# Chunked RWKV recurrence phase: ordering of the tensor engine's PSUM writes and `wv` reads against the copies that drain the transposed values

A Trainium2 kernel in raw Bass, reviewed for correctness before it was run.

## The reference

~~~python
import jax, jax.numpy as jnp
from jax import lax
import numpy as np
D_MODEL = 1024
BATCH = 1
SEQ = 512
DEPTH = 1
DEC_BATCH = 8
DEC_SEQ = 1
PAST_LEN = 4096
PAGE_SIZE = 128
CHUNK = 128
A_HEADS = 8
A_HEAD_DIM = D_MODEL // A_HEADS
A_WIDTH = A_HEADS * A_HEAD_DIM
B_HEAD_DIM = 64
B_HEADS = D_MODEL // B_HEAD_DIM
B_WIDTH = B_HEADS * B_HEAD_DIM
W_LORA = 64
A_LORA = 64
G_LORA = 128
SHIFT_WIDTH = 3 * B_WIDTH + W_LORA + A_LORA + G_LORA
OFF_U = 0
OFF_V = A_WIDTH
OFF_SHIFT = 2 * A_WIDTH
OFF_GATE_A = OFF_SHIFT + SHIFT_WIDTH
OFF_GATE_B = OFF_GATE_A + D_MODEL
IN_COLS = OFF_GATE_B + D_MODEL
N_GROUPS = 4
EXPERTS_PER_GROUP = 8
N_EXPERTS = N_GROUPS * EXPERTS_PER_GROUP
TOP_K = 2
D_EXPERT = 256
RMS_EPS = 1e-6
LN_EPS = 1e-5
GN_EPS = 64e-5
kernel_name = 'hybrid_sgu_rwkv7_hmoe_step'
def rms_norm(x, g):
    xf = x.astype(jnp.float32)
    y = xf * lax.rsqrt(jnp.mean(xf * xf, axis=-1, keepdims=True) + RMS_EPS)
    return (y * g.astype(jnp.float32)).astype(x.dtype)
def head_norm(x, w, b, eps):
    xf = x.astype(jnp.float32)
    mu = jnp.mean(xf, axis=-1, keepdims=True)
    xc = xf - mu
    var = jnp.mean(xc * xc, axis=-1, keepdims=True)
    y = xc * lax.rsqrt(var + eps) * w.astype(jnp.float32) + b.astype(jnp.float32)
    return y.astype(x.dtype)
def spatial_gating(v, w_s, b_s):
    bsz, t_len = v.shape[0], v.shape[1]
    n_chunks = -(-t_len // CHUNK)
    pad = n_chunks * CHUNK - t_len
    vp = jnp.pad(v, ((0, 0), (0, pad), (0, 0), (0, 0))).reshape(bsz, n_chunks, CHUNK, A_HEADS, A_HEAD_DIM)
    causal = jnp.tril(jnp.ones((CHUNK, CHUNK), dtype=bool))
    w_c = jnp.where(causal[None], w_s, 0.0)
    s = jnp.einsum('hts,bcshn->bcthn', w_c, vp) + jnp.transpose(b_s)[None, None, :, :, None]
    return s.reshape(bsz, n_chunks * CHUNK, A_HEADS, A_HEAD_DIM)[:, :t_len]
def wkv7_scan(s0, r, w, k, v, a, b):
    def step(s, inp):
        r_t, w_t, k_t, v_t, a_t, b_t = inp
        sa = jnp.einsum('bhij,bhj->bhi', s, a_t)
        s = s * w_t[:, :, None, :] + sa[..., :, None] * b_t[..., None, :] + v_t[..., :, None] * k_t[..., None, :]
        y = jnp.einsum('bhij,bhj->bhi', s, r_t)
        return s, y
    xs = (jnp.moveaxis(r, 1, 0), jnp.moveaxis(w, 1, 0), jnp.moveaxis(k, 1, 0),
          jnp.moveaxis(v, 1, 0), jnp.moveaxis(a, 1, 0), jnp.moveaxis(b, 1, 0))
    s_last, ys = lax.scan(step, s0, xs)
    return jnp.moveaxis(ys, 0, 1), s_last
def token_mixers(xn, wkv0, shift0, w_in, sgu_ln_w, sgu_ln_b, sgu_w_s, sgu_b, rwkv_mu,
                 w_lora_up, w_bias, a_lora_up, a_bias, g_lora_up, k_k, k_a, r_k,
                 lnx_w, lnx_b, proj_a, proj_b, w_out):
    bsz, t_len = xn.shape[0], xn.shape[1]
    f32 = jnp.float32
    proj = jnp.einsum('btd,dc->btc', xn, w_in)
    u = jax.nn.gelu(proj[..., OFF_U:OFF_V])
    v = jax.nn.gelu(proj[..., OFF_V:OFF_SHIFT]).reshape(bsz, t_len, A_HEADS, A_HEAD_DIM)
    cols = proj[..., OFF_SHIFT:OFF_GATE_A]
    gate_a = jax.nn.sigmoid(proj[..., OFF_GATE_A:OFF_GATE_B])
    gate_b = jax.nn.sigmoid(proj[..., OFF_GATE_B:IN_COLS])
    v_n = head_norm(v, sgu_ln_w, sgu_ln_b, LN_EPS)
    y_a = u * spatial_gating(v_n, sgu_w_s, sgu_b).reshape(bsz, t_len, A_WIDTH)
    prev = jnp.concatenate([shift0[:, None, :].astype(cols.dtype), cols[:, :-1]], axis=1)
    xs = cols + (prev - cols) * rwkv_mu
    o = 3 * B_WIDTH
    r = xs[..., 0:B_WIDTH]
    k = xs[..., B_WIDTH:2 * B_WIDTH]
    vb = xs[..., 2 * B_WIDTH:o]
    w_d = xs[..., o:o + W_LORA]
    a_d = xs[..., o + W_LORA:o + W_LORA + A_LORA]
    g_d = xs[..., o + W_LORA + A_LORA:SHIFT_WIDTH]
    w_log = -jax.nn.softplus(-(w_bias + jnp.tanh(w_d) @ w_lora_up)) - 0.5
    decay = jnp.exp(-jnp.exp(w_log.astype(f32)))
    a = jax.nn.sigmoid(a_bias + a_d @ a_lora_up)
    g = jax.nn.sigmoid(g_d) @ g_lora_up
    hs = (bsz, t_len, B_HEADS, B_HEAD_DIM)
    kk = (k * k_k).astype(f32).reshape(hs)
    kk = kk / jnp.maximum(jnp.sqrt(jnp.sum(kk * kk, axis=-1, keepdims=True)), 1e-12)
    k = k * (1.0 + (a - 1.0) * k_a)
    r_h = r.astype(f32).reshape(hs)
    k_h = k.astype(f32).reshape(hs)
    v_h = vb.astype(f32).reshape(hs)
    a_h = a.astype(f32).reshape(hs)
    y, wkv_new = wkv7_scan(wkv0.astype(f32), r_h, decay.reshape(hs), k_h, v_h, -kk, kk * a_h)
    y = head_norm(y, lnx_w, lnx_b, GN_EPS)
    bonus = jnp.sum(r_h * k_h * r_k.astype(f32), axis=-1, keepdims=True) * v_h
    y_b = (y + bonus).astype(xn.dtype).reshape(bsz, t_len, B_WIDTH) * g
    merged = gate_a * (y_a @ proj_a) + gate_b * (y_b @ proj_b)
    out = merged @ w_out
    return out, wkv_new.astype(wkv0.dtype), cols[:, -1], v_n
def hier_moe(x2d, router_group, router_group_bias, router_expert, router_expert_bias,
             moe_w_gate, moe_w_up, moe_w_down):
    f32 = jnp.float32
    lg = (x2d @ router_group + router_group_bias).astype(f32)
    grp = jnp.argmax(lg, axis=-1)
    p_grp = jnp.max(jax.nn.softmax(lg, axis=-1), axis=-1, keepdims=True)
    le = (x2d @ router_expert + router_expert_bias).astype(f32).reshape(-1, N_GROUPS, EXPERTS_PER_GROUP)
    le_g = jnp.einsum('tg,tge->te', jax.nn.one_hot(grp, N_GROUPS, dtype=f32), le)
    top_v, top_i = lax.top_k(le_g, TOP_K)
    weights = p_grp * jax.nn.softmax(top_v, axis=-1)
    eid = grp[:, None] * EXPERTS_PER_GROUP + top_i
    combine = jnp.sum(jax.nn.one_hot(eid, N_EXPERTS, dtype=f32) * weights[..., None], axis=1).astype(x2d.dtype)
    y = jnp.zeros_like(x2d)
    for e in range(N_EXPERTS):
        h = jax.nn.silu(x2d @ moe_w_gate[e]) * (x2d @ moe_w_up[e])
        y = y + combine[:, e:e + 1] * (h @ moe_w_down[e])
    return y
def setup_inputs(seed: int = 0) -> dict:
    key = jax.random.key(seed)
    ks = iter(jax.random.split(key, 40))
    nrm = lambda shape, scale: scale * jax.random.normal(next(ks), shape, jnp.float32)
    L = DEPTH
    decay_speed = jnp.tile(jnp.linspace(-6.5, -1.5, B_WIDTH, dtype=jnp.float32)[None], (L, 1))
    return {
        'x_prompt': nrm((BATCH, SEQ, D_MODEL), 1.0),
        'x_sample': nrm((DEC_BATCH, DEC_SEQ, D_MODEL), 1.0),
        'state_wkv': nrm((L, DEC_BATCH, B_HEADS, B_HEAD_DIM, B_HEAD_DIM), 0.5),
        'state_shift': nrm((L, DEC_BATCH, SHIFT_WIDTH), 1.0),
        'norm_mix_w': 1.0 + nrm((L, D_MODEL), 0.05),
        'w_in': nrm((L, D_MODEL, IN_COLS), D_MODEL ** -0.5),
        'sgu_ln_w': 1.0 + nrm((L, A_HEADS, A_HEAD_DIM), 0.05),
        'sgu_ln_b': nrm((L, A_HEADS, A_HEAD_DIM), 0.01),
        'sgu_w_s': nrm((L, A_HEADS, CHUNK, CHUNK), 0.5 * CHUNK ** -0.5),
        'sgu_b': 1.0 + nrm((L, A_HEADS, CHUNK), 0.05),
        'rwkv_mu': jax.random.uniform(next(ks), (L, SHIFT_WIDTH), jnp.float32),
        'w_lora_up': nrm((L, W_LORA, B_WIDTH), 0.5 * W_LORA ** -0.5),
        'w_bias': decay_speed + nrm((L, B_WIDTH), 0.1),
        'a_lora_up': nrm((L, A_LORA, B_WIDTH), 0.5 * A_LORA ** -0.5),
        'a_bias': nrm((L, B_WIDTH), 0.1),
        'g_lora_up': nrm((L, G_LORA, B_WIDTH), G_LORA ** -0.5),
        'k_k': 0.85 + nrm((L, B_WIDTH), 0.05),
        'k_a': 1.0 + nrm((L, B_WIDTH), 0.05),
        'r_k': nrm((L, B_HEADS, B_HEAD_DIM), 0.1),
        'lnx_w': 1.0 + nrm((L, B_HEADS, B_HEAD_DIM), 0.05),
        'lnx_b': nrm((L, B_HEADS, B_HEAD_DIM), 0.01),
        'proj_a': nrm((L, A_WIDTH, D_MODEL), A_WIDTH ** -0.5),
        'proj_b': nrm((L, B_WIDTH, D_MODEL), B_WIDTH ** -0.5),
        'w_out': nrm((L, D_MODEL, D_MODEL), D_MODEL ** -0.5),
        'norm_ffn_w': 1.0 + nrm((L, D_MODEL), 0.05),
        'router_group': nrm((L, D_MODEL, N_GROUPS), D_MODEL ** -0.5),
        'router_group_bias': nrm((L, N_GROUPS), 0.01),
        'router_expert': nrm((L, D_MODEL, N_EXPERTS), D_MODEL ** -0.5),
        'router_expert_bias': nrm((L, N_EXPERTS), 0.01),
        'moe_w_gate': nrm((L, N_EXPERTS, D_MODEL, D_EXPERT), D_MODEL ** -0.5),
        'moe_w_up': nrm((L, N_EXPERTS, D_MODEL, D_EXPERT), D_MODEL ** -0.5),
        'moe_w_down': nrm((L, N_EXPERTS, D_EXPERT, D_MODEL), D_EXPERT ** -0.5),
        'norm_final_w': 1.0 + nrm((D_MODEL,), 0.05),
    }
def reference(x_prompt, x_sample, state_wkv, state_shift, norm_mix_w, w_in, sgu_ln_w, sgu_ln_b,
              sgu_w_s, sgu_b, rwkv_mu, w_lora_up, w_bias, a_lora_up, a_bias, g_lora_up, k_k, k_a,
              r_k, lnx_w, lnx_b, proj_a, proj_b, w_out, norm_ffn_w, router_group, router_group_bias,
              router_expert, router_expert_bias, moe_w_gate, moe_w_up, moe_w_down, norm_final_w):
    xp, xs = x_prompt, x_sample
    bp, tp = xp.shape[0], xp.shape[1]
    n_prompt_tokens = bp * tp
    wkv_p_list, shift_p_list, wkv_s_list, shift_s_list, v_s_list = [], [], [], [], []
    for l in range(DEPTH):
        mix_w = (w_in[l], sgu_ln_w[l], sgu_ln_b[l], sgu_w_s[l], sgu_b[l], rwkv_mu[l], w_lora_up[l],
                 w_bias[l], a_lora_up[l], a_bias[l], g_lora_up[l], k_k[l], k_a[l], r_k[l],
                 lnx_w[l], lnx_b[l], proj_a[l], proj_b[l], w_out[l])
        wkv0_p = jnp.zeros((bp, B_HEADS, B_HEAD_DIM, B_HEAD_DIM), xp.dtype)
        shift0_p = jnp.zeros((bp, SHIFT_WIDTH), xp.dtype)
        out_p, wkv_p, shift_p, _ = token_mixers(rms_norm(xp, norm_mix_w[l]), wkv0_p, shift0_p, *mix_w)
        out_s, wkv_s, shift_s, v_s = token_mixers(rms_norm(xs, norm_mix_w[l]), state_wkv[l], state_shift[l], *mix_w)
        xp = xp + out_p
        xs = xs + out_s
        tokens = jnp.concatenate([rms_norm(xp, norm_ffn_w[l]).reshape(-1, D_MODEL),
                                  rms_norm(xs, norm_ffn_w[l]).reshape(-1, D_MODEL)], axis=0)
        f = hier_moe(tokens, router_group[l], router_group_bias[l], router_expert[l],
                     router_expert_bias[l], moe_w_gate[l], moe_w_up[l], moe_w_down[l])
        xp = xp + f[:n_prompt_tokens].reshape(xp.shape)
        xs = xs + f[n_prompt_tokens:].reshape(xs.shape)
        wkv_p_list.append(wkv_p)
        shift_p_list.append(shift_p)
        wkv_s_list.append(wkv_s)
        shift_s_list.append(shift_s)
        v_s_list.append(v_s)
    y_prompt = rms_norm(xp, norm_final_w)
    y_sample = rms_norm(xs, norm_final_w)
    return (y_prompt, y_sample, jnp.stack(wkv_p_list), jnp.stack(shift_p_list),
            jnp.stack(wkv_s_list), jnp.stack(shift_s_list), jnp.stack(v_s_list))
_drawn_inputs = setup_inputs
def setup_inputs(seed=0):
    import zlib
    import numpy as np
    out = dict(_drawn_inputs(seed))
    spreads = {}
    factors = {'sgu_ln_b': 5.736,
     'w_lora_up': 3.339,
     'lnx_w': 2.685,
     'lnx_b': 6.945,
     'router_group_bias': 13.921,
     'router_expert_bias': 3.963}
    for name, (base, spread) in spreads.items():
        noise = np.random.default_rng([zlib.crc32(name.encode()), seed]).standard_normal(out[name].shape)
        drawn = base * np.exp(spread * noise) if base else spread * noise
        out[name] = __import__('jax').numpy.asarray(drawn.astype(out[name].dtype))
    for name, factor in factors.items():
        out[name] = (out[name] * factor).astype(out[name].dtype)
    return out
~~~

## The kernel before

This version failed with a data race:

~~~text
PsumBankConflict: PSUM bank conflict (core 0): PE WRITE(ck_b13) and the earlier Activation READ(ck_b13) both use PSUM bank 7, partitions 64-95, and nothing orders them: the earlier instruction is Activation instruction #250 and engine PE is only synchronized with Activation instructions through #249. Two engines may not access one 2048-byte PSUM bank within the same 32-partition quadrant at the same time, reads included and whether or not their bytes overlap (here partitions 64-127 on Activation and 64-95 on PE): the bank is one single-ported RAM per partition and the hardware does not arbitrate. On trn2 the NEFF runs to completion and NRT reports TRAINIUM_NC_ERROR_TYPE_PSUM_COLLISION (NRT_EXEC_COMPLETED_WITH_ERR, code 1004), a colliding read can return corrupted data and a colliding Activation or DVE write is mostly dropped; measured for every pairing of a PE write, an Activation read or write and a DVE read or write in one block, clean across quadrants and across banks. Order the two with a semaphore wait, or put them on different banks. (neuron-cc's scheduler fences such pairs, in a pass concourse does not run; Tile serializes the accesses to each PSUM bank.)
Prior Instruction I-7235 : ACT Activation wait:S[k_tb1]>=2 out=[dt.float32@ck_wv_set+66048:[[1024, 64], [128, 4], [1, 64]]] in=[dt.float32@ck_b13_set+32768:[[512, 64], [1, 256]], 0, 1, 0] func=ActivationFunctionType.Copy  update:S[k_v_e1]++1
[cut]
~~~

Parts that the change does not touch are left out, as marked.

~~~python
import math
from collections import namedtuple
from contextlib import ExitStack
import concourse.bass as bass
from concourse import mybir
F32 = mybir.dt.float32
I32 = mybir.dt.int32
ALU = mybir.AluOpType
ACT = mybir.ActivationFunctionType
AX = mybir.AxisListType
P = 128
D = 1024
NK = D // P
TP = 512
TS = 8
T = TP + TS
TH = T // 2
NT = TP // P
HD = 64
NP = D // P
CH = 64
NC = TP // CH
G = 2
GP = NP // G
LEVELS = (2, 4, 8, 16)
BL = 32
OFF_V = D
OFF_SHIFT = 2 * D
SHIFT = 3 * D + 256
NSH = SHIFT // P
OFF_GA = OFF_SHIFT + SHIFT
OFF_GB = OFF_GA + D
NE = 32
NG = 4
EG = NE // NG
DE = 256
CAP = P // 2
SLOTS = 7
SPARE = 26 % SLOTS
DOWNS = 8
SPARE_D = NE % DOWNS
EXTRA = 2 * T // CAP
DECAY = -math.exp(-0.5)
RMS_EPS, LN_EPS, GN_EPS = 1e-6, 1e-5, 64e-5
VEC_NAMES = ("norm_mix_w", "w_bias", "a_bias", "k_k", "k_a", "r_k", "lnx_w", "lnx_b", "norm_ffn_w", "rwkv_mu")
VEC = {name: (n * NP, NSH if name == "rwkv_mu" else NP) for n, name in enumerate(VEC_NAMES)}
NVEC = (len(VEC_NAMES) - 1) * NP + NSH
NVEC_ACT = 5
SHIFT_ROWS = TS * NSH // 2
SETS = 3
RKV = (1, 0, 2)
RKV_SETS = 3 * NP // 2
GATES_AHEAD = [("gate", 0), ("gate", 1)] + [(kind, n + 2 * (kind == "gate")) for n in range(NP - 2) for kind in ("branch", "gate")] \
# ... lines 54 to 62 left out
RSQRT_STEPS = 1 + 3 * 3
ROOT_STEPS = 2 * RSQRT_STEPS
# ... lines 65 to 82 left out
def open_phase(nc):
    ctx, sems = ExitStack(), []
    def sem(name):
        sems.append(nc.alloc_semaphore(name))
# ... lines 87 to 91 left out
    return ctx, (lambda n, s, d=F32: ctx.enter_context(nc.sbuf_tensor(n, s, d))), \
        (lambda n, s, d=F32: ctx.enter_context(nc.psum_tensor(n, s, d))), sem
# ... lines 94 to 704 left out
                                         in1=at_pair(m.bonus, p), op0=ALU.mult, op1=ALU.mult)
                eng.scalar_tensor_tensor(out=at_pair(m.br, p), in0=at_pair(m.br, p), scalar=key[:, 1, p:p + 1],
                                         in1=at_pair(m.bonus, p), op0=ALU.mult, op1=ALU.mult).then_inc(s_norm_used, 1)
            def values(p):
                s = p // 2 * 3 + 2
                eng.wait_ge(s_bo, p + 1)
                mixed(s, p % 2, at_pair(m.v, p))
            def bonus(p):
                eng.wait_ge(s_mixed, 2 * (p // 2 * 3 + 2) + p % 2 + 1)
                eng.wait_ge(s_norm_used, p + 1)
                eng.wait_ge(s_bo_read, p + 1)
                eng.tensor_tensor(at_pair(m.bonus, p), ta[p % 2][:, :], at_pair(m.v, p), ALU.mult).then_inc(s_bonus, 1)
            for i in range(NP // 2):
                p, s = 2 * i, 3 * i
                if i:
                    c12(s - 1)
                    scaled(p - 2)
                    values(p - 2)
                u2(s)
                if i:
                    values(p - 1)
                    bonus(p - 2)
                    scaled(p - 1)
                u3(s)
                if i:
                    bonus(p - 1)
                c22(s)
                c21(s)
                c12(s)
                key_rows(p)
                key_rows(p + 1)
                u2(s + 1)
                keys(p)
                scanned(p)
                u3(s + 1)
                scanned(p + 1)
                c22(s + 1)
                keys(p + 1)
                c21(s + 1)
                c12(s + 1)
                received(p)
                products(p)
                u2(s + 2)
                received(p + 1)
                if i == NP // 2 - 1:
                    norms(p)
                products(p + 1)
                u3(s + 2)
                if i < NP // 2 - 1:
                    norms(p)
                c22(s + 2)
                norms(p + 1)
                if i == NP // 2 - 1:
                    scaled(p)
                c21(s + 2)
            p, s = NP - 2, RKV_SETS - 1
            c12(s)
            scaled(p + 1)
            values(p)
            bonus(p)
            values(p + 1)
            eng.wait_ge(s_ex, NP)
            eng.wait_ge(s_norm_used, NP)
            first_rows(eng, m, NP - 1, lo, s_first)
            bonus(p + 1)
def load_uv(eng, m, a, slot, h):
    for n, off in enumerate((OFF_V, 0)):
        eng.dma_start(m.w_uv[:, slot, n], w_cols(a["w_in"], slice(h * P + off, h * P + off + P))).then_inc(m.s_uv[slot], 16)
def phase_chunks(nc, m, a):
    ctx, sb, ps, sem = open_phase(nc)
    with ctx:
        pi, L, bk = m.pi, m.L, m.bk
        bkt = sb("ck_bkt", [P, NP, P])
        wv = sb("ck_wv", [P, NP, 2, HD])
        mbs = [sb(f"ck_mb{n}", [P, NP, P]) for n in range(2)]
        nb = sb("ck_nb", [P, NP, CH])
        X = sb("ck_X", [P, NP, CH])
        Z = sb("ck_Z", [P, NP, BL])
        V = sb("ck_V", [P, NP, CH])
        rh = sb("ck_rh", [P, NP, HD])
        st = sb("ck_st", [P, NP, HD])
        sh = m.lora_in[0:3 * NSH, 0:3 * P].rearrange("r (n c) -> r n c", n=3)
        sto = m.kk_flat[0:HD, 0:NP * P].rearrange("i (n c) -> i n c", c=P)
        bank = [[m.psv[:, 0], m.psv[:, 1], ps("ck_b02", [P, 512]), ps("ck_b03", [P, 512])],
                [ps(f"ck_b1{n}", [P, 512]) for n in range(4)]]
        s_step, s_zero, s_px, s_pi, s_ar, s_bk, s_fin, s_sto, s_out = \
            (sem("k_" + n) for n in ("step", "zero", "px", "pi", "ar", "bk", "fin", "sto", "out"))
        s_lw, s_sv, s_sh, s_sv_e, s_sh_e, s_t2 = (sem("k_" + n) for n in ("lw", "sv", "sh", "sv_e", "sh_e", "t2"))
        first_v, first_u = m.w_uv[:, 0, 0], m.w_uv[:, 0, 1]
        def pair_sems(name):
            return [sem(f"k_{name}{g}") for g in range(G)]
        s_none = sem("k_none")
        s_eo, s_tk, s_tb, s_zt, s_w, s_x, s_z, s_rhs, s_ry, s_u, s_y, s_s = \
            (pair_sems(n) for n in ("eo", "tk", "tb", "zt", "w", "x", "z", "rhs", "ry", "u", "y", "s"))
        s_mb, s_lk, s_nb, s_bkt, s_v_e, s_x1, s_z1, s_w_e, s_x_e, s_z_e, s_rh_e, s_u_e, s_y_e, s_st, s_s0 = \
            (pair_sems(n) for n in ("mb", "lk", "nb", "bkt", "v_e", "x1", "z1", "w_e", "x_e", "z_e", "rh_e", "u_e",
                                    "y_e", "st", "s0"))
        NL = len(LEVELS) + 1
        block = ctx.enter_context(nc.Block())
        def grp(g):
            return slice(g * GP, (g + 1) * GP)
        def b4(ap):
            return ap[:, 0:GP * P].rearrange("p (n c) -> p n c", c=P)
        def b64(ap, at=0):
            return ap[:, at:at + GP * HD].rearrange("p (n c) -> p n c", c=HD)
        def b32(ap):
            return ap[:, 0:GP * BL].rearrange("p (n c) -> p n c", c=BL)
        def bx(g):
            return b64(bank[g][3], GP * HD)
        def rows_of(half, j):
            return slice(half.start + BL * j, half.start + BL * (j + 1))
        lo, hi = slice(0, HD), slice(HD, P)
        cols_of = [slice(BL * j, BL * (j + 1)) for j in range(2)]
        def heads(g):
            for n in range(GP):
                for own, other in ((lo, hi), (hi, lo)):
                    yield n, g * GP + n, own, other
        def tokens(c):
            return slice(c * CH, (c + 1) * CH)
        def running(c, first, last):
            return m.cum[:, :, c * (CH + 1) + first:c * (CH + 1) + last]
        def a_rows(eng, c, rows, which):
            eng.tensor_tensor(L[rows, :, which, 0:CH], m.kk[rows, :, tokens(c)], running(c, 0, CH)[rows], ALU.mult)\
               .then_inc(s_ar, 1)
        def r_rows(eng, c, rows, which):
            eng.tensor_tensor(L[rows, :, which, CH:P], m.r[rows, :, tokens(c)], running(c, 1, CH + 1)[rows], ALU.mult)\
               .then_inc(s_ar, 1)
        def b_k_rows(eng, c, rows):
            at = tokens(c)
            others = hi if rows == lo else lo
            eng.tensor_tensor(bk[rows, :, rows], m.br[rows, :, at], pi[rows, :, :], ALU.mult).then_inc(s_bk, 1)
            eng.tensor_tensor(bk[rows, :, others], m.k[rows, :, at], pi[rows, :, :], ALU.mult).then_inc(s_bk, 1)
        @block.tensor
        def _(eng):
            def scores(c, g):
                b = bank[g]
                if c:
                    eng.wait_ge(s_ar, c * 4)
                    eng.wait_ge(s_bk, c * 4)
                    eng.wait_ge(s_rh_e[g], 2 * c)
                    eng.wait_ge(s_w_e[g], c * NL)
                for n in range(GP):
                    p = g * GP + n
                    for rows, which in ((lo, 0), (hi, 1)):
                        eng.matmul(b4(b[0])[rows, n, :], bk[rows, p, rows], L[rows, p, which, :], start=True, stop=True)
                    for rows, others, which in ((lo, hi, 0), (hi, lo, 1)):
                        last = eng.matmul(b4(b[1])[others, n, :], bk[rows, p, others], L[rows, p, which, :],
                                          start=True, stop=True)
                last.then_inc(s_eo[g], 1)
            def turn_x(c, g):
                eng.wait_ge(s_x1[g], c + 1)
                eng.wait_ge(s_mb[g], c + 1)
                for n, p, own, other in heads(g):
                    for j, cols in enumerate(cols_of):
                        rows = rows_of(own, j)
                        last = eng.matmul(b32(bank[g][0])[rows, n, :], X[rows, p, cols], m.ident[rows, rows], start=True, stop=True)
                last.then_inc(s_zt[g], 1)
            def turn_bk(c, g):
                b = bank[g]
                if c:
                    eng.wait_ge(s_st[g], c)
                elif g == 1:
                    eng.wait_ge(s_sh_e, 1)
                for n in range(GP):
                    p = g * GP + n
                    last = eng.transpose(b4(b[2])[:, n, :], bk[:, p, :], m.ident[:, :])
                last.then_inc(s_tk[g], 1)
            def turn_v(c, g):
                b = bank[g]
                if c:
                    eng.wait_ge(s_y_e[g], c)
                elif g == 1:
                    eng.wait_ge(s_sv_e, 1)
                for n, p, own, other in heads(g):
                    last = eng.matmul(b64(b[3])[other, n, :], m.v[own, p, tokens(c)], m.ident[own, own], start=True, stop=True)
                last.then_inc(s_tb[g], 1)
            def level(c, lv):
                for g in range(G):
                    if lv == 0:
                        eng.wait_ge(s_z1[g], c + 1)
                        eng.wait_ge(s_lk[g], 2 * c + 2)
                    else:
                        eng.wait_ge(s_z_e[g], c * (NL - 1) + lv)
                    for n, p, own, other in heads(g):
                        if lv < NL - 1:
                            for j, cols in enumerate(cols_of):
                                last = eng.matmul(b32(bank[g][1])[rows_of(other if lv else own, j), n, :], nb[rows_of(own, j), p, cols],
                                                  Z[rows_of(own, j), p, :], start=True, stop=True)
                        else:
                            last = eng.matmul(b32(bank[g][1])[rows_of(other, 1), n, :], nb[rows_of(own, 0), p, cols_of[1]],
                                              Z[rows_of(own, 0), p, :], start=True, stop=True)
                    last.then_inc(s_w[g], 1)
                for g in range(G):
                    if lv == 2:
                        old_rhs(c, g)
                    if lv == 3:
                        old_y(c, g)
                for g in range(G):
                    if lv == 0:
                        eng.wait_ge(s_bkt[g], c + 1)
                        eng.wait_ge(s_none, G)
                    else:
                        eng.wait_ge(s_x_e[g], c * NL + lv)
                    eng.wait_ge(s_w_e[g], c * NL + lv + 1)
                    if lv < NL - 1:
                        update(g, other_half=lv > 0, both=lv < NL - 2)
                    else:
                        for n, p, own, other in heads(g):
                            last = eng.matmul(bx(g)[rows_of(other, 0), n, cols_of[1]], V[rows_of(other, 1), p, 0:BL],
                                              X[rows_of(other, 1), p, cols_of[1]], start=True, stop=True)
                        last.then_inc(s_x[g], 1)
            def update(g, other_half, both):
                for n, p, own, other in heads(g):
                    for j, cols in enumerate(cols_of):
                        at = rows_of(other if other_half else own, j)
                        if both or j == 0:
                            new_z = eng.matmul(b32(bank[g][2])[rows_of(own, j), n, :], X[at, p, cols], V[at, p, 0:BL],
                                               start=True, stop=True)
                        new_x = eng.matmul(bx(g)[rows_of(other, j), n, cols], V[at, p, 0:BL], X[at, p, cols], start=True, stop=True)
                new_z.then_inc(s_z[g], 1)
                new_x.then_inc(s_x[g], 1)
            def old_rhs(c, g):
                eng.wait_ge(s_s0[g], c * 2 + 2)
                eng.wait_ge(s_v_e[g], c * 2 + 2)
                for n in range(GP):
                    p = g * GP + n
                    eng.matmul(b64(bank[g][0])[hi, n, :], L[:, p, 0, 0:CH], wv[:, p, 0, :], start=True, stop=True)
                    last = eng.matmul(b64(bank[g][0])[lo, n, :], L[:, p, 1, 0:CH], wv[:, p, 1, :], start=True, stop=True)
                last.then_inc(s_rhs[g], 1)
            def old_y(c, g):
                eng.wait_ge(s_rh_e[g], c * 2 + 1)
                for n in range(GP):
                    p = g * GP + n
                    eng.matmul(b64(bank[g][0], GP * HD)[lo, n, :], wv[:, p, 0, :], L[:, p, 0, CH:P], start=True, stop=True)
                    last = eng.matmul(b64(bank[g][0], GP * HD)[hi, n, :], wv[:, p, 1, :], L[:, p, 1, CH:P], start=True, stop=True)
                last.then_inc(s_ry[g], 1)
            def corrected(c, g):
                eng.wait_ge(s_rh_e[g], c * 2 + 2)
                eng.wait_ge(s_x_e[g], c * NL + NL)
                for n, p, own, other in heads(g):
                    last = eng.matmul(b64(bank[g][2])[own, n, :], X[other, p, :], rh[other, p, :], start=True, stop=True)
                last.then_inc(s_u[g], 1)
            def new_state(c, g):
                eng.wait_ge(s_u_e[g], c * 2 + 2)
                for n in range(GP):
                    p = g * GP + n
                    eng.matmul(b64(bank[g][2])[lo, n, :], bkt[:, p, 0:HD], wv[:, p, 0, :], start=True, stop=True)
                    last = eng.matmul(b64(bank[g][2])[hi, n, :], bkt[:, p, HD:P], wv[:, p, 1, :], start=True, stop=True)
                last.then_inc(s_s[g], 1)
            def new_y(c, g):
                mb = mbs[c % 2]
                for n in range(GP):
                    p = g * GP + n
                    eng.matmul(b64(bank[g][3])[lo, n, :], wv[lo, p, 0, :], mb[lo, p, CH:P], start=True, stop=True)
                    last = eng.matmul(b64(bank[g][3])[hi, n, :], wv[hi, p, 1, :], mb[hi, p, CH:P], start=True, stop=True)
                last.then_inc(s_y[g], 1)
            for n in range(3):
                last = eng.transpose(bank[1][2][0:3 * NSH, n * P:(n + 1) * P],
                                     m.shift_last[:, 3 * n:3 * n + 3, :].rearrange("p t c -> p (t c)"), m.ident[:, :])
            last.then_inc(s_sh, 1)
            scores(0, 0)
            scores(0, 1)
            eng.wait_ge(s_lw, 6)
            for n in range(6):
                for rows in (lo, hi):
                    last = eng.matmul(bank[1][3][rows, n * HD:(n + 1) * HD],
                                      V[rows, n, :], m.ident[rows, rows], start=True, stop=True)
            last.then_inc(s_sv, 1)
            for c in range(NC):
                for g in range(G):
                    turn_x(c, g)
                for g in range(G):
                    turn_bk(c, g)
                for g in range(G):
                    turn_v(c, g)
                for lv in range(NL):
                    level(c, lv)
                if c + 1 < NC:
                    scores(c + 1, 0)
                for g in range(G):
                    corrected(c, g)
                if c + 1 < NC:
                    scores(c + 1, 1)
                for g in range(G):
                    new_state(c, g)
                for g in range(G):
                    new_y(c, g)
            for g in range(G):
                eng.wait_ge(s_st[g], NC)
                for n in range(GP):
                    last = eng.transpose(b4(bank[g][2])[0:HD, n, :], st[:, g * GP + n, :], m.ident[:, :])
                last.then_inc(s_fin, 1)
            x = row_blocks(m.xT, m.xS)
            eng.wait_ge(m.s_uv[0], 32)
            product(eng, m.psv[:, 0], first_v[:, 0:NK // 2, :], x.a11, last=False).then_inc(m.s_hp, 1)
            eng.wait_ge(s_t2, 2 * (NK // 2))
            product(eng, m.psv[:, 1], m.t2_first, x.s2, last=False).then_inc(m.s_hp, 1)
        @block.scalar
        def _(eng):
            def exponentials(c):
                if c > 1:
                    eng.wait_ge(s_bk, c * 4 - 4)
                eng.activation(pi[:, :, :], running(c, 1, CH + 1), ACT.Exp, scale=-1.0).then_inc(s_pi, 1)
                eng.wait_ge(s_pi, c)
                eng.activation(running(c, 0, CH + 1), running(c, 0, CH + 1), ACT.Exp).then_inc(s_px, 1)
            eng.activation(V[:, 1, :].rearrange("p (b n) -> p b n", b=TS), m.lw_sample[:, :, :].rearrange("p n b -> p b n"),
                           ACT.Exp).then_inc(s_lw, 1)
            for n, t in ((0, m.r), (2, m.k), (3, m.v), (4, m.kk), (5, m.br)):
                eng.activation(V[:, n, :].rearrange("p (b n) -> p b n", b=TS), t[:, :, TP:T].rearrange("p n b -> p b n"),
                               ACT.Copy).then_inc(s_lw, 1)
            eng.wait_ge(s_sh, 1)
            eng.activation(sh[:, :, :], bank[1][2][0:3 * NSH, 0:3 * P].rearrange("r (n c) -> r n c", n=3), ACT.Copy)\
               .then_inc(s_sh_e, 1)
            eng.wait_ge(s_sv, 1)
            eng.activation(m.sv[:, :, :], bank[1][3][:, 0:6 * HD].rearrange("p (n j) -> p n j", n=6), ACT.Copy)\
               .then_inc(s_sv_e, 1)
            for c in range(NC):
                for g in range(G):
                    eng.wait_ge(s_zt[g], c + 1)
                    eng.activation(Z[:, grp(g), :], b32(bank[g][0]), ACT.Copy).then_inc(s_z1[g], 1)
                for g in range(G):
                    if c:
                        eng.wait_ge(s_st[g], c)
                        eng.wait_ge(s_y[g], c)
                        eng.activation(wv[lo, grp(g), 0, :], st[lo, grp(g), :], ACT.Copy).then_inc(s_s0[g], 1)
                for g in range(G):
                    eng.wait_ge(s_tk[g], c + 1)
                    eng.activation(bkt[:, grp(g), :], b4(bank[g][2]), ACT.Copy).then_inc(s_bkt[g], 1)
                eng.wait_ge(s_tb[1], c + 1)
                eng.activation(wv[hi, grp(1), 0, :], b64(bank[1][3])[hi], ACT.Copy).then_inc(s_v_e[1], 1)
                eng.activation(wv[lo, grp(1), 1, :], b64(bank[1][3])[lo], ACT.Copy).then_inc(s_v_e[1], 1)
                for lv in range(NL):
                    if lv < NL - 1:
                        for g in range(G):
                            eng.wait_ge(s_z[g], c * (NL - 1) + lv + 1)
                            eng.activation(Z[:, grp(g), :], b32(bank[g][2]), ACT.Copy).then_inc(s_z_e[g], 1)
                    if lv == 2:
                        for g in range(G):
                            eng.wait_ge(s_rhs[g], c + 1)
                            eng.activation(rh[:, grp(g), :], b64(bank[g][0]), ACT.Copy).then_inc(s_rh_e[g], 1)
                    for g in range(G):
                        eng.wait_ge(s_x[g], c * NL + lv + 1)
                        kept = slice(0, CH) if lv < NL - 1 else cols_of[1]
                        eng.activation(X[:, grp(g), kept], bx(g)[:, :, kept], ACT.Copy).then_inc(s_x_e[g], 1)
                    if lv == 0 and c + 1 < NC:
                        exponentials(c + 1)
                    if lv == 3:
                        for g in range(G):
                            eng.wait_ge(s_ry[g], c + 1)
                            eng.activation(m.r[:, grp(g), tokens(c)], b64(bank[g][0], GP * HD), ACT.Copy).then_inc(s_rh_e[g], 1)
                for g in range(G):
                    eng.wait_ge(s_u[g], c + 1)
                    eng.activation(wv[lo, grp(g), 0, :], b64(bank[g][2])[lo], ACT.Copy).then_inc(s_u_e[g], 1)
            for g in range(G):
                eng.wait_ge(s_fin, g + 1)
                eng.activation(sto[:, grp(g), :], b4(bank[g][2])[0:HD], ACT.Copy).then_inc(s_sto, 1)
        @block.vector
        def _(eng):
            step = Steps(eng, s_step)
            def masked_n(c, g):
                eng.wait_ge(s_eo[g], c + 1)
                eng.tensor_tensor(mbs[c % 2][:, grp(g), :], b4(bank[g][0]),
                                  m.causal[:, :].unsqueeze(1).to_broadcast([P, GP, P]), ALU.mult).then_inc(s_mb[g], 1)
            def masked_k(c, g, rows, which):
                mask = m.causal[:, :].unsqueeze(1).to_broadcast([P, GP, P])
                eng.wait_ge(s_eo[g], c + 1)
                eng.tensor_tensor(L[rows, grp(g), which, :], b4(bank[g][1])[rows], mask[rows], ALU.mult).then_inc(s_lk[g], 1)
            def corrected(c, g):
                eng.wait_ge(s_u[g], c + 1)
                eng.tensor_copy(wv[hi, grp(g), 1, :], b64(bank[g][2])[hi]).then_inc(s_u_e[g], 1)
            def new_state(c, g):
                eng.wait_ge(s_s[g], c + 1)
                if c:
                    eng.wait_ge(s_s0[g], c * 2 + 2)
                step.did(eng.tensor_tensor(st[:, grp(g), :], b64(bank[g][2]), st[:, grp(g), :], ALU.add))
                step.wait()
                eng.tensor_tensor(st[:, grp(g), :], st[:, grp(g), :],
                                  running(c, CH, CH + 1)[:, grp(g), :].to_broadcast([P, GP, HD]), ALU.mult).then_inc(s_st[g], 1)
                y = m.r[:, grp(g), tokens(c)]
                eng.wait_ge(s_y[g], c + 1)
                eng.wait_ge(s_rh_e[g], c * 2 + 2)
                eng.tensor_tensor(y, b64(bank[g][3]), y, ALU.add).then_inc(s_y_e[g], 1)
            for g in range(G):
                masked_n(0, g)
            for g in range(G):
                masked_k(0, g, hi, 0)
                masked_k(0, g, lo, 1)
            eng.wait_ge(s_zero, 2)
            for c in range(NC):
                eng.wait_ge(s_tb[0], c + 1)
                eng.tensor_copy(wv[hi, grp(0), 0, :], b64(bank[0][3])[hi]).then_inc(s_v_e[0], 1)
                eng.tensor_copy(wv[lo, grp(0), 1, :], b64(bank[0][3])[lo]).then_inc(s_v_e[0], 1)
                for lv in range(NL):
                    if lv == 0 and c == 0:
                        eng.wait_ge(s_tb[1], 1)
                        eng.wait_ge(s_v_e[1], 2)
                        eng.wait_ge(s_v_e[0], 2)
                        for g in range(G):
                            eng.memset(bx(g), 0.0).then_inc(s_none, 1)
                    for g in range(G):
                        eng.wait_ge(s_w[g], c * NL + lv + 1)
                        if lv < NL - 1:
                            eng.tensor_tensor(V[:, grp(g), 0:BL], b32(bank[g][1]),
                                              m.levels[:, lv, :].unsqueeze(1).to_broadcast([P, GP, BL]), ALU.mult)\
                               .then_inc(s_w_e[g], 1)
                        else:
                            eng.tensor_copy(V[:, grp(g), 0:BL], b32(bank[g][1])).then_inc(s_w_e[g], 1)
                    if lv == 2 and c + 1 < NC:
                        eng.wait_ge(s_px, c + 1)
                        eng.wait_ge(s_rhs[0], c + 1)
                        eng.wait_ge(s_rhs[1], c + 1)
                        a_rows(eng, c + 1, lo, 0)
                    if lv == 3 and c + 1 < NC:
                        eng.wait_ge(s_ry[0], c + 1)
                        eng.wait_ge(s_ry[1], c + 1)
                        r_rows(eng, c + 1, lo, 0)
                if c + 1 < NC:
                    masked_n(c + 1, 0)
                    masked_k(c + 1, 0, hi, 0)
                for g in range(G):
                    corrected(c, g)
                if c + 1 < NC:
                    masked_k(c + 1, 0, lo, 1)
                    masked_n(c + 1, 1)
# ... lines 1129 to 1851 left out
HALVED = NE - 3
# ... lines 1853 to 1863 left out
EMPTY = 1 << 14
PITCH = 1 << 10
def phase_tail(nc, m, a):
    ctx, sb, ps, sem = open_phase(nc)
    NTT = NT + 1
    NL = NG + NE
# ... lines 1870 to 2752 left out
INPUTS = ('x_prompt', 'x_sample', 'state_wkv', 'state_shift', 'norm_mix_w', 'w_in', 'sgu_ln_w', 'sgu_ln_b', 'sgu_w_s',
# ... lines 2754 to 2756 left out
OUTPUTS = (("y_prompt", (1, TP, D)), ("y_sample", (TS, 1, D)), ("new_wkv_prompt", (1, 1, 2 * NP, HD, HD)),
# ... lines 2758 to 2761 left out
def build(nc, a):
# ... lines 2763 to 2765 left out
    m.d_tok = nc.dram_tensor("d_tok", (T, D), F32, kind="Internal").ap()
    m.d_x2 = nc.dram_tensor("d_x2", (T, D), F32, kind="Internal").ap()
    m.d_y2 = nc.dram_tensor("d_y2", (4 * PITCH, D // 2), F32, kind="Internal").ap()
    def scope(side="left"):
        ctx = ExitStack()
        return ctx, lambda name, shape, dt=F32: ctx.enter_context(nc.sbuf_tensor(name, shape, dt, side=side))
    whole, sb = scope()
    with whole:
        m.s_set = [whole.enter_context(nc.semaphore(f"s_set{x}")) for x in range(SETS)]
        m.s_uv = [whole.enter_context(nc.semaphore(f"s_uv{x}")) for x in range(2)]
        m.s_S = whole.enter_context(nc.semaphore("s_S"))
        m.s_gl = whole.enter_context(nc.semaphore("s_gl"))
        m.s_hp = whole.enter_context(nc.semaphore("s_hp"))
        m.s_prod = whole.enter_context(nc.semaphore("s_prod"))
        m.s_w_hi = whole.enter_context(nc.semaphore("s_w_hi"))
        m.s_low0 = whole.enter_context(nc.semaphore("s_low0"))
        m.s_wkv = whole.enter_context(nc.semaphore("s_wkv"))
        m.s_rt = whole.enter_context(nc.semaphore("s_rt"))
        m.s_w_out = whole.enter_context(nc.semaphore("s_w_out"))
        m.s_gate_up = [[whole.enter_context(nc.semaphore(f"s_gate_up{x}{half}")) for half in range(2)] for x in range(SLOTS)]
        m.s_down = [whole.enter_context(nc.semaphore(f"s_down{x}")) for x in range(DOWNS)]
# ... lines 2787 to 2797 left out
        with mixer:
# ... lines 2799 to 2813 left out
            with rwkv:
# ... lines 2815 to 2826 left out
                m.psv = across.enter_context(nc.psum_tensor("psv", [P, 2, 512], F32))
                phase_chunks(nc, m, a)
            m.ya = mixer.enter_context(nc.sbuf_tensor("ya", [P, NP, T], F32))
            m.S = spare[:, 0:HD * HD].rearrange("p (i j) -> p i j", j=HD)
            m.ys = mixer.enter_context(nc.sbuf_tensor("ys", [P, HD], F32))
            m.gl = mixer.enter_context(nc.sbuf_tensor("gl", [P, D], F32))
            m.w_set = mixer.enter_context(nc.sbuf_tensor("w_set", [P, SETS, NK, 2 * P], F32))
            m.w_sum = mixer.enter_context(nc.sbuf_tensor("w_sum", [P, 2, 3, NK // 2, P], F32))
            m.g = mixer.enter_context(nc.sbuf_tensor("g", [P, 3, 2, T], F32))
            m.T2 = mixer.enter_context(nc.sbuf_tensor("T2", [P, 8, HD], F32))
            m.sa = mixer.enter_context(nc.sbuf_tensor("sa", [P, HD], F32))
# ... lines 2838 to 2847 left out
            m.psA = across.enter_context(nc.psum_tensor("tl_psA", [P, 2, 512], F32))
# ... lines 2849 to 2859 left out
def kernel(**inputs):
# ... lines 2861 to 2865 left out
    for name in INPUTS:
        arrays[f"in_{name}"] = _np.ascontiguousarray(inputs[name])
        a[name] = nc.dram_tensor(f"in_{name}", arrays[f"in_{name}"].shape, F32, kind="ExternalInput").ap()
    for name, shape in OUTPUTS:
        a[name] = nc.dram_tensor(f"out_{name}", shape, F32, kind="ExternalOutput").ap()
# ... lines 2871 to 2874 left out
~~~

## The change

In each 64-token chunk, the transposed values of a group land in `bank[g][3]` and are copied into `wv`, by the vector engine for group 0 and the scalar engine for group 1. The block-inverse updates then use the upper half of the same bank, `bx(g)`. The change makes the tensor engine wait for both copies of a group before that group's first update of the chunk writes the bank. The later read of `wv` in `old_rhs` relies on that same wait, so its own copy of the wait goes away.

~~~diff
--- before.py
+++ after.py
@@ -901,8 +901,9 @@
                         old_y(c, g)
                 for g in range(G):
                     if lv == 0:
                         eng.wait_ge(s_bkt[g], c + 1)
+                        eng.wait_ge(s_v_e[g], c * 2 + 2)
                         eng.wait_ge(s_none, G)
                     else:
                         eng.wait_ge(s_x_e[g], c * NL + lv)
                     eng.wait_ge(s_w_e[g], c * NL + lv + 1)
@@ -924,9 +925,8 @@
                 new_z.then_inc(s_z[g], 1)
                 new_x.then_inc(s_x[g], 1)
             def old_rhs(c, g):
                 eng.wait_ge(s_s0[g], c * 2 + 2)
-                eng.wait_ge(s_v_e[g], c * 2 + 2)
                 for n in range(GP):
                     p = g * GP + n
                     eng.matmul(b64(bank[g][0])[hi, n, :], L[:, p, 0, 0:CH], wv[:, p, 0, :], start=True, stop=True)
                     last = eng.matmul(b64(bank[g][0])[lo, n, :], L[:, p, 1, 0:CH], wv[:, p, 1, :], start=True, stop=True)
~~~

## The check

The check is the build for the chip, then a run in the instruction-level simulator with its race detector on. The run must end, and the outputs must be finite and agree with the reference within bounds. The ways it can end:

A. it passes
B. a data race: two accesses to the same memory (SBUF, PSUM or DRAM) that nothing orders, a PSUM bank conflict among them
C. a semaphore race: a wait that different increments can meet, or an increment or clear that is not ordered with a wait and can change what the wait sees
D. deadlock or hang: instructions wait on each other for ever, whether the build finds the cycle, the simulator stops, or the run times out
E. NaN or inf turns up in an output or on the way
F. wrong values: finite, but they differ from the reference by more than the check allows
G. a read of memory that was never written or still holds another tile's data, or an access out of bounds
H. the build refuses the kernel: no space, an operand or instruction that the hardware rules do not allow, or a check of the builder such as low-precision accumulation
I. the chip stops the program with an error

## The review, before the run

**The reported conflict.** The scalar read waited on `k_tb1 >= 2`, so it belongs to chunk 1. It is `eng.activation(wv[hi, grp(1), 0, :], b64(bank[1][3])[hi], ACT.Copy)`. The PE write at partitions 64-95 is the first `new_x` of `update` for g=1. In chunk 0, `eng.wait_ge(s_none, G)` covers it, because the memset follows `eng.wait_ge(s_v_e[1], 2)`. From chunk 1 on, `s_none` stays at 2 and orders nothing. The Trainium skill's PSUM page says a bank is shared per 32-partition quadrant, reads included, so disjoint columns do not help.

**The new wait.** `s_v_e[g]` rises by two per chunk, from one engine per group: vector for g=0, scalar for g=1. At chunk c the target `c * 2 + 2` is met only after both copies of that chunk. With c=1, g=1 it is 4, which covers #250 and the `lo` copy after it. Different engines' increments cannot be confused.

**The removed wait.** `old_rhs` runs at lv 2. By then the PE has passed the lv 0 loop for both groups with the same target, so the `wv` value halves are complete. The state halves keep `s_s0[g] >= c * 2 + 2`.

**Deadlock.** The scalar copy for g=1 needs `s_zt`, `s_tk`, `s_tb[1]` and, for c>0, `s_st` and `s_y` from the previous chunk. The PE parts come before level 0 in program order. The vector copy for g=0 already precedes the `s_w_e[0]` increment on which the PE waits. No cycle appears.

**Other uses of the banks, chunk 1 onward:**
- Bank 0: `turn_x` waits `s_mb`; level 0 waits `s_z1`; `old_y` waits `s_rh_e >= 2c+1`; the next `scores` waits `s_rh_e >= 2(c+1)`.
- Bank 1: level 0 waits `s_lk >= 2c+2`; each update waits `s_w_e` before the next level's W; the next `scores` waits `(c+1)*NL`, with NL=5.
- Bank 2: `turn_bk` waits `s_st`; the lv 0 update waits `s_bkt`; later levels wait `s_z_e`, four per chunk; `new_state` waits `s_u_e >= 2c+2`. The scalar and vector `corrected` reads take different quadrants.
- Bank 3: `turn_v` waits `s_y_e >= c`; lv 0 now waits `s_v_e`; later levels wait `s_x_e`; `corrected` waits `c*NL+NL` before `new_y` overwrites the low columns.

**Memset in chunk 0 only.** This is the place that deserves the least trust for values. `bx` occupies columns 256-511. `turn_v` and `new_y` stay within 0-255. Updates write only diagonal 32-by-32 blocks, and the last level writes only block (0,1). Block (1,0) therefore keeps its zero in every chunk.

Block (0,1) is stale during lv 0-3 of chunk 1 and is copied into `X`. `turn_x` and the updates read only diagonal blocks of `X`. The last level rewrites (0,1), and `kept = cols_of[1]` copies it before `corrected` reads all of `X`. The staged sample data in columns 256-383 of `bank[1][3]` is drained before the memset.

**SBUF reuse.** New `wv` values are written after `s_tb`, which the PE raises after the previous `new_state` and `new_y`. `V` is rewritten after `s_w`, following the prior update's reads. `rh`, `bkt` and `Z` are likewise rewritten only after PE semaphores that follow their last readers. `a_rows` and `r_rows` wait for `s_rhs` and `s_ry` of both groups.

**Tail.** `product` into `psv` follows the last `s_rh_e` and `s_w_e` waits for group 0. The final transposes wait `s_st[g] >= NC`.

**Shapes, dtypes, numerics.** The edit adds no operand or arithmetic. The remaining doubt is the code left out, mainly the end of the vector stream and the GPSIMD stream that prepares `X`, `nb` and the state copies, plus later phases the earlier run never reached.

A 84%, B 7%, C 1%, D 2%, E 1%, F 4%, G 0.5%, H 0.3%, I 0.2%

Forecast: A

## The result

The version passed the check. It also gave the right result on a Trainium2 chip.

## Why

**What the earlier run decides.** The earlier version failed on bank 7, `ck_b13`, which is `bank[1][3]`. The reader waited on `S[k_tb1]>=2`, so it is chunk 1 (`c = 1`). Its output offset 66048 is 64·1024 + 512, which is partition 64, pair 4, slot 0. That is `eng.activation(wv[hi, grp(1), 0, :], b64(bank[1][3])[hi], ACT.Copy)`. The write at partitions 64-95 fits the first `new_x` of `update` for group 1, where `other` is `hi` and `j` is 0.

The report says PE was synchronized with the scalar engine only through #249. In the scalar stream the instruction before the copy is the `bkt` copy of group 1, and `eng.wait_ge(s_bkt[g], c + 1)` was the PE's last wait on that engine. The order stopped one instruction short.

**Why chunk 0 was clean.** The memset of `bx(g)` follows `eng.wait_ge(s_v_e[1], 2)`, and the PE waits `eng.wait_ge(s_none, G)`. Its target `G` is the same in every chunk and is met in chunk 0, so from chunk 1 on that line orders nothing.

**The new order.** `eng.wait_ge(s_v_e[g], c * 2 + 2)` now stands before the first update at `lv == 0`. Group 1 gets two increments per chunk, both from the scalar engine, so at `c = 1` the target 4 means both copies are complete. Later levels wait on `s_x_e[g]`, which the scalar engine raises after those copies.

For group 0 the copies are on the vector engine, ahead of the `V` writes that raise `s_w_e[0]`. The PE waits for that count in the same loop, so the new line is decisive for group 1.

**The removed wait.** `old_rhs` reads both halves of `wv` at `lv == 2`. The PE has then passed the `lv == 0` waits of both groups with the same target. The state halves keep `eng.wait_ge(s_s0[g], c * 2 + 2)`.

**No cycle.** On the PE, `turn_v(c, g)` comes first and raises `s_tb[g]`; the new wait comes later, in `level(c, 0)`. The scalar copies wait for `s_tb[1]`, and before that for `s_zt`, `s_tk`, `s_y` and `s_st`. The PE raises the first three earlier in its own stream, and `turn_bk` has already waited for the `s_st` count. So the PE is the waiter, and what it waits for needs nothing later from the PE.

**Slips that would have broken it, all not run:**
- A target of `c + 1` is 2 at `c = 1`, which chunk 0 has already reached. The same conflict would return.
- A target of `c * 2 + 1` covers only the `hi` copy. The `lo` copy would still be exposed to the `new_x` writes to the low half.
- The wait placed before `turn_v(c, g)` would stop the PE: the copy needs `s_tb[g]`, which `turn_v` raises after that point.

**Values.** The upper half of the bank is zeroed once. Updates write only diagonal 32-by-32 blocks and the last level writes block (0,1), so block (1,0) stays zero. The passing comparison agrees with this.

**Not settled.** No run drops `s_none` in later chunks, so whether it is needed there rests on reading the code. The pass does not show how much slack any other ordering has.

## On a chip

A simulator pass leaves open how the engines' accesses overlap in real time; here the chip also gave the right result. The Trainium skill's PSUM page says a read near the edge of a collision can return wrong data even without the error being raised, so the ordering argument rests on the wait in the code and the race detector more than on one good chip run.

## The review in hindsight

The review was right. The deciding step was to find why the conflict appears only from chunk 1: "From chunk 1 on, `s_none` stays at 2 and orders nothing." It then counted the new wait: "With c=1, g=1 it is 4, which covers #250 and the `lo` copy after it." These two steps show that the edit closes the reported pair and the next one behind it.

It also checked the other half of the edit, that the wait removed from `old_rhs` is implied by the one at `lv == 0` for both groups, and that moving a wait earlier on the PE makes no cycle, since `turn_v` precedes it. The one-time memset, which it trusted least, was closed by listing which blocks are written; the comparison bears that out. No real flaw shows.

## What to carry to other kernels

When a wait on a one-time setup step also orders a repeated hazard, it does so only on the first trip; check what orders the same pair on the second. When a wait is moved earlier to cover a PSUM bank, count its target against the increments per trip, confirm that it still dominates the place it was taken from, and confirm that its producer needs nothing issued after it. The Trainium skill's PSUM page makes the unit bank and 32-partition quadrant, so one engine's read of one half of a bank's columns must be ordered against another engine's write to the other half in the same quadrant.
